# A change to a kernel

A Trainium2 kernel in Tile. Each change is traced through the code before it is run; then its result is given, and at the end why.

## The inputs

From the reference program:

~~~python
D_MODEL = 1024
BATCH = 1
SEQ = 1024
DEPTH = 1
MLA_HEADS = 8
QK_NOPE_DIM = 64
QK_ROPE_DIM = 32
QK_HEAD_DIM = QK_NOPE_DIM + QK_ROPE_DIM
V_HEAD_DIM = 64
Q_LORA_RANK = 384
KV_LORA_RANK = 256
ROPE_THETA = 10000.0
Q_BLOCK = 128
RWKV_HEADS = 8
RWKV_HEAD_DIM = 64
RWKV_DIM = RWKV_HEADS * RWKV_HEAD_DIM
DECAY_LORA = 64
AAA_LORA = 64
GATE_LORA = 128
GN_EPS = RWKV_HEAD_DIM * 1e-5
MLA_COLS = Q_LORA_RANK + KV_LORA_RANK + QK_ROPE_DIM
RWKV_COLS = 3 * RWKV_DIM + DECAY_LORA + AAA_LORA + GATE_LORA
GATE_COLS = 2 * D_MODEL
IN_COLS = MLA_COLS + RWKV_COLS + GATE_COLS
D_FF = 4 * D_MODEL
PLE_DIM = 256
RMS_EPS = 1e-6
kernel_name = "hybrid_mla_rwkv7_gated_block"
_first_inputs = setup_inputs
_narrow_inputs = setup_inputs
~~~

The reference program's inputs, by name, type and shape:

~~~text
x: float32 [1, 1024, 1024]
p: float32 [1, 1, 1024, 256]
positions: int32 [1, 1024]
g_mix: float32 [1, 1024]
w_in: float32 [1, 1024, 4512]
g_q_a: float32 [1, 384]
w_uq: float32 [1, 384, 768]
g_kv_a: float32 [1, 256]
w_ukv: float32 [1, 256, 1024]
w_o_mla: float32 [1, 512, 1024]
mu_rwkv: float32 [1, 1792]
w0: float32 [1, 512]
w2: float32 [1, 64, 512]
a0: float32 [1, 512]
a2: float32 [1, 64, 512]
g2: float32 [1, 128, 512]
k_k: float32 [1, 512]
k_a: float32 [1, 512]
r_k: float32 [1, 8, 64]
ln_x_w: float32 [1, 512]
ln_x_b: float32 [1, 512]
w_o_rwkv: float32 [1, 512, 1024]
w_out: float32 [1, 1024, 1024]
g_ffn: float32 [1, 1024]
w_ffn_up: float32 [1, 1024, 4096]
w_ffn_down: float32 [1, 4096, 1024]
g_ple: float32 [1, 1024]
w_ple_gate: float32 [1, 1024, 1024]
w_ple_proj: float32 [1, 256, 1024]
g_final: float32 [1024]
~~~

## The kernel

This version passes the check below. Parts that the changes do not touch are left out, as marked.

~~~python
import math
from contextlib import ExitStack
import numpy as np
import concourse.bass as bass
import concourse.tile as tile
from concourse import mybir
from concourse.masks import make_identity
from concourse._compat import with_exitstack
F32 = mybir.dt.float32
F32R = mybir.dt.float32r
BF16 = mybir.dt.bfloat16
I32 = mybir.dt.int32
AF = mybir.ActivationFunctionType
ALU = mybir.AluOpType
AX = mybir.AxisListType
PSUM = bass.MemoryType.PSUM
DRAM = bass.MemoryType.DRAM
P = 128
D = 1024
S = 1024
NB = D // P
H = 8
NOPE = 64
ROPE = 32
QKD = NOPE + ROPE
VD = 64
QR = 384
KVR = 256
RD = 512
MLA_COLS = QR + KVR + ROPE
RWKV_COLS = 3 * RD + 256
G0 = MLA_COLS + RWKV_COLS
DFF = 4096
PLE = 256
RMS_EPS = 1e-6
GN_EPS = 64 * 1e-5
EXPH = math.exp(-0.5)
CH = 64
NCH = S // CH
GT = 128
# ... lines 41 to 47 stand in the diff
T_PROJ = 4
EV = 2
ORDER = (0, 1, 2, 3)
V0 = 1
T_LEFT = 60
T_REST = 40
RV0 = 2
def rope_columns():
    f = (np.float32(10000.0) ** (-np.arange(16, dtype=np.float32) / np.float32(16))).astype(np.float32)
    p = np.arange(P)
    cos = p < 96
    sign = np.where(cos | (p % 32 >= 16), 1.0, -1.0)
    return np.stack([f[p % 16], sign, np.where(cos, math.pi / 2, 0.0)], 1).astype(np.float32)
@with_exitstack
def tile_block(
    ctx, tc, x, p, positions, g_mix, w_in, g_q_a, w_uq, g_kv_a, w_ukv, w_o_mla,
    mu_rwkv, w0, w2, a0, a2, g2, k_k, k_a, r_k, ln_x_w, ln_x_b, w_o_rwkv,
    w_out, g_ffn, w_ffn_up, w_ffn_down, g_ple, w_ple_gate, w_ple_proj, g_final, freq, out,
):
    nc = tc.nc
    V, A, T, G = nc.vector, nc.scalar, nc.tensor, nc.gpsimd
    names = iter(range(10**7))
    x, out = x[0], out[0]
    p = p[0, 0]
    w_in, w_uq, w_ukv, w_o_mla = w_in[0], w_uq[0], w_ukv[0], w_o_mla[0]
    w2, a2, g2, w_o_rwkv, w_out = w2[0], a2[0], g2[0], w_o_rwkv[0], w_out[0]
    w_up, w_down, w_pg, w_pp = w_ffn_up[0], w_ffn_down[0], w_ple_gate[0], w_ple_proj[0]
    cp = ctx.enter_context(tc.tile_pool(name="const", bufs=1))
    wp = ctx.enter_context(tc.tile_pool(name="wts", bufs=2))
    psq = {}
    LOH = (slice(0, 64), slice(64, 128))
    dp = ctx.enter_context(tc.tile_pool(name="scratch", bufs=1, space=DRAM))
    def nm(s):
        return f"{s}_{next(names)}"
    def pool(stack, name, space=None):
        kw = {} if space is None else {"space": space}
        return stack.enter_context(tc.tile_pool(name=name, bufs=1, reuse_waits="tile", **kw))
    def psd(shape=(P, 2, 512), s="psd"):
        return psq["p"].tile(list(shape), F32, tag="psd", bufs=psq["nd"], name=nm(s))
    def psa(shape=(P, 512), s="psa"):
        return psq["p"].tile(list(shape), F32, tag="psa", bufs=2, name=nm(s))
    def pss(shape=(P, 2, 512), s="pss"):
        return psq["p"].tile(list(shape), F32, tag="pss", bufs=2, name=nm(s))
    def scratch(shape, s):
        return dp.tile(list(shape), F32, tag=s, name=s)
    p0 = ctx.enter_context(ExitStack())
    psq["p"], psq["nd"] = pool(p0, "ps0", PSUM), 3
    def load_w(W, r0, kb, c0, cw):
        raw = wp.tile([P, kb, cw], F32, tag="wr", bufs=WR, name=nm("wr"))
        nc.sync.dma_start(raw, W[r0:r0 + kb * P, c0:c0 + cw].rearrange("(k q) c -> q k c", q=P))
        return raw
    col = {}
    def load_params(rows, q, name):
# ... lines 101 to 103 left out
        at = 0
        for key, ap, k in rows:
            if key == "r_k":
# ... lines 107 to 109 left out
            q.dma_start(prow[at:at + k], ap)
            col[key] = (pc, at)
            at += k
        return prow, pc, n
    def param_columns(prow, pc, n):
        ps = psa(s="pps")
        T.transpose(out=ps[:, :n], in_=prow, identity=ident[:n, :n])
        V.tensor_copy(pc, ps[:, :n])
    def pcol(name, j=0, n=1):
        pc, at = col[name]
        return pc[:, at + j:at + j + n]
    xst = ctx.enter_context(ExitStack())
    xp = pool(xst, "xslots")
    def xslot(i, dt=F32R, s="xs"):
        return xp.tile([P, S], dt, tag=f"x{i}", name=nm(s))
    s0 = ctx.enter_context(ExitStack())
    tp = pool(s0, "st0")
    def ta(s="ta"):
        return tp.tile([P, S], F32, tag="ta", bufs=13, name=nm(s))
    xts, kraw = [], []
    for tb in range(NB):
        xts.append(ta("xt"))
        nc.sync.dma_start(xts[tb], x[tb * P:(tb + 1) * P, :])
        if tb in (1, 3):
            kraw.append(load_w(w_in, 0, NB, MLA_COLS + RD + len(kraw) * P, P))
    ident = cp.tile([P, P], F32, name="ident")
    make_identity(nc, ident)
# ... lines 137 to 143 left out
    G.memset(cmask, 0.0)
    G.affine_select(out=cmask, in_=cmask, pattern=[[-1, P]], compare_op=ALU.is_ge, fill=NEG, base=0, channel_multiplier=1)
    m_incl = cp.tile([P, CH], F32, name="m_incl")
    m_strict = cp.tile([P, CH], F32, name="m_strict")
    for m, off in ((m_incl, 0), (m_strict, -1)):
        G.memset(m, 1.0)
        for h in range(2):
            r = slice(h * 64, h * 64 + 64)
            G.affine_select(out=m[r], in_=m[r], pattern=[[1, CH]], compare_op=ALU.is_ge, fill=0.0, base=off, channel_multiplier=-1)
# ... lines 153 to 159 left out
    ones = cp.tile([P, P], F32, name="ones")
    V.memset(ones, 1.0)
# ... lines 162 to 164 left out
    def rms_rstd(pool, ss, n, eps, w):
        v = pool.tile([P, w], F32, name=nm("rv"), tag=f"rv{w}")
        s = pool.tile([P, w], F32, name=nm("rs"), tag=f"rs{w}")
        r = pool.tile([P, w], F32, name=nm("rr"), tag=f"rr{w}")
        V.tensor_scalar(v, ss, 1.0 / n, eps, ALU.mult, ALU.add)
        A.activation(s, v, AF.Sqrt)
        V.reciprocal(r, s)
        V.tensor_tensor(s, r, r, ALU.mult)
        V.tensor_tensor(s, s, v, ALU.mult)
        V.tensor_scalar(s, s, -0.5, 1.5, ALU.mult, ALU.add)
        V.tensor_tensor(r, r, s, ALU.mult)
        return r
    def split_w(views, kb, m):
        wh = wp.tile([P, kb, m], F32R, tag="wh", bufs=2, name=nm("wh"))
        wl = wp.tile([P, kb, m], F32R, tag="wl", bufs=2, name=nm("wl"))
        for dst, src in views:
            A.copy(dst(wh), src)
            V.tensor_tensor(dst(wl), src, dst(wh).bitcast(F32), ALU.subtract)
        return wh, wl
    def mm_steps(acc, wh, wl, kb, rh, rl):
        for wt, rr in ((wh, (rh, rl)), (wl, (rh,))):
            for k in range(kb):
                for ri, r in enumerate(rr):
                    for h in range(2):
                        T.matmul(acc[:, h, :], lhsT=wt[:, k, :], rhs=r[k][:, h * 512:h * 512 + 512],
                                 start=wt is wh and k == 0 and ri == 0, stop=wt is wl and k == kb - 1)
                yield 0.43 * len(rr)
    def mm_cols(acc, wh, wl, kb, rh, rl, sl):
        for wt, rr in ((wh, (rh, rl)), (wl, (rh,))):
            for k in range(kb):
                for ri, r in enumerate(rr):
                    T.matmul(acc, lhsT=wt[:, k, :], rhs=r[k][:, sl], start=wt is wh and k == 0 and ri == 0, stop=wt is wl and k == kb - 1)
    def flat(t):
        return t.rearrange("q h c -> q (h c)")
    def dense(W, r0, kb, c0, ncols, rh, rl, evac, chunk=128, m0=0, hold=0, mid=None):
        held = []
        for c in range(c0, c0 + ncols, chunk):
            cw = min(chunk, c0 + ncols - c)
            raw = load_w(W, r0, kb, c, cw)
            for m in range(0, cw, P):
                wh, wl = split_w([(lambda t: t, raw[:, :, m:m + P])], kb, P)
                acc = psd()
                yield from mm_steps(acc, wh, wl, kb, rh, rl)
                held.append((m0 + (c - c0 + m) // P, acc))
                if len(held) == hold:
                    mid()
                if len(held) >= hold:
                    hold = 0
                    for e in held:
                        evac(*e)
                    held = []
    def run(g):
        for _ in g:
            pass
# ... lines 219 to 237 left out
    def col_stats(pool, sq, dst_ps, c):
        for tb in range(NB):
            T.matmul(dst_ps[:, tb * c[1] + c[0]:tb * c[1] + c[0] + 1], lhsT=sq[:, tb * P:(tb + 1) * P], rhs=ones[:, 0:1], start=True, stop=True)
    def bcast_tokens(pool, r, dst, i):
        ps = psa(s="rT")
        T.transpose(out=ps[:NB, :P], in_=r, identity=ident)
# ... lines 244 to 247 left out
    def sumsq_rstd(pool, tot, n, dst, i):
        st = psa(s="st")
        col_stats(pool, tot, st, (0, 1))
        bcast_tokens(pool, rms_rstd(pool, st[:, :NB], n, RMS_EPS, NB), dst, i)
    def add_square(tt, acc, i, b):
        if i == 0:
            acc[0] = tt("ssq")
            A.activation(acc[0], b, AF.Square)
        else:
            t = tt("sq")
            A.activation(t, b, AF.Square)
            V.tensor_tensor(acc[0], acc[0], t, ALU.add)
    def split_act(src, hi, lo, scale=None):
        if scale is None:
            A.copy(hi, src)
            V.tensor_tensor(lo, src, hi.bitcast(F32), ALU.subtract)
        else:
            A.activation(hi, src, AF.Copy, scale=scale)
            V.scalar_tensor_tensor(lo, src, scale, hi.bitcast(F32), ALU.mult, ALU.subtract)
# ... lines 267 to 281 left out
    prj_d = scratch([D, S], "prj_d")
# ... lines 283 to 291 left out
    with s0:
# ... lines 293 to 296 left out
        for q in range(4):
            two = range(2 * q, 2 * q + 2)
# ... lines 299 to 307 left out
            sl = slice(q * 256, q * 256 + 256)
            for f in range(0, NB, 2):
                pt = psa(s="xT")
# ... lines 311 to 334 left out
        ps = psa((P, 4, P), s="selps")
# ... lines 336 to 343 left out
        def evac_k(j, acc):
# ... lines 345 to 351 left out
            for h in range(2):
                hs = slice(h * 512, h * 512 + 512)
# ... lines 354 to 382 left out
        for which in range(3):
            for j in range(4):
                cs = slice(j * P, (j + 1) * P)
# ... lines 386 to 389 left out
                for h in range(2):
                    hs = slice(h * 512, h * 512 + 512)
# ... lines 392 to 427 left out
    with ExitStack() as wk:
# ... lines 429 to 431 left out
        def t4(s="t4"):
            return mp.tile([P, S], F32, tag="t4", bufs=2, name=nm(s))
# ... lines 434 to 453 left out
        def norm_latent(ms, n, g, i):
            rb = te("rb")
# ... lines 456 to 460 left out
        def kpe_raw():
            raw = load_w(w_in, 0, NB, QR + KVR, ROPE)
# ... lines 463 to 516 left out
        with ExitStack() as rg:
            ep = src["early"] = pool(rg, "early")
            def early(g):
                sw, k, a, e1, e2, ah = (t2k(n) for n in ("sw", "k", "a", "e1", "e2", "ah"))
# ... lines 521 to 533 left out
                for c in range(2):
                    ps = psa((P, 4, CH), s="L")
                    for j in range(4):
                        for h in range(2):
                            R = LOH[h]
# ... lines 539 to 543 left out
            def inverse(b):
# ... lines 545 to 548 left out
                X = ep.tile([P, 32, 32], F32, tag="X", bufs=1, name=nm("X"))
# ... lines 550 to 552 left out
                pr = ep.tile([P, 1024], F32, tag="prd", bufs=1, name=nm("prd"))
# ... lines 554 to 597 left out
        with ExitStack() as rg:
            kp = pool(rg, "late")
            def pre(g):
# ... lines 601 to 607 left out
                for h in range(2):
                    R = LOH[h]
# ... lines 610 to 618 left out
                for h in range(2):
                    R = LOH[h]
# ... lines 621 to 629 left out
                st = kp.tile([P, 8, 2, CH], F32, tag="st", bufs=2, name=nm("st"))
# ... lines 631 to 636 left out
                for c in range(2):
                    ar = kp.tile([P, 8, CH], F32, tag="ar", bufs=4, name=nm("ar"))
                    for h in range(2):
                        R, O = LOH[h], LOH[1 - h]
                        ps = psa((P, 4, P), s="sc")
# ... lines 642 to 649 left out
                return kp.tile([P, 2, 4, CH], F32, tag="W", bufs=2, name=nm("W"))
            def chain(ci):
                g, c = divmod(ci, 2)
                G_ = grp[g]
                q3, st, dc, ar = G_["q3"], G_["st"], G_["dc"], G_[c]
# ... lines 655 to 661 left out
                v, W = state["v"], state["W"]
                pv = psa((P, 4, CH), s="vT")
                for j in range(4):
                    for h in range(2):
                        R, O = LOH[h], LOH[1 - h]
# ... lines 667 to 676 left out
                for h in range(2):
                    R = LOH[h]
                    V.tensor_tensor(dt[R], W[R, h], dc[R, c:8:2].unsqueeze(2).to_broadcast([64, 4, CH]), ALU.mult)
                pc_ = psx.tile([P, 2, 4, CH], F32, tag="pc", bufs=1, name=nm("pc"))
                py = psx.tile([P, 4, CH], F32, tag="py", bufs=1, name=nm("py"))
# ... lines 682 to 686 left out
                for j in range(4):
                    for h in range(2):
                        R = LOH[h]
                        T.matmul(py[R, j, :], lhsT=q3[R, 2, 2 * j + c, :], rhs=W[R, h, j, :], start=j == 0, stop=False)
                yield 2
                for j in range(4):
                    for h in range(2):
                        R = LOH[h]
# ... lines 695 to 702 left out
                for h in range(2):
                    R = LOH[h]
# ... lines 705 to 721 left out
            def finish(g, yc, ys):
# ... lines 723 to 726 left out
                pt = psa((P, 4, 2, CH), s="yT")
                for j in range(4):
                    for cc in range(2):
                        for h in range(2):
                            R = LOH[h]
# ... lines 732 to 744 left out
            def recurrence():
                W = new_w()
# ... lines 747 to 763 left out
    with ExitStack() as rg:
        sp = pool(rg, "att")
        scale = QKD**-0.5
        N, R, X = slice(0, 64), slice(64, 96), slice(96, 128)
        def slot(i, dt=F32, s="slot"):
            return sp.tile([P, S], dt, tag=f"s{i}", name=nm(s))
# ... lines 770 to 806 left out
        with ExitStack() as pst:
# ... lines 808 to 822 left out
            def value_weights():
                views = []
                for k in range(2):
                    raw = load_w(w_ukv, k * P, 1, 0, H * 128).rearrange("q o (h c) -> q (o h) c", c=128)
# ... lines 827 to 831 left out
            def values(b0, b1, ps):
                for tb in range(b0, b1):
                    acc = ps()
                    n = 0
                    for k in range(2):
                        for a, b in ((ch, wv[0]), (cl, wv[0]), (ch, wv[1])):
                            T.matmul(acc, lhsT=a[k][:, tb * P:(tb + 1) * P], rhs=b[:, k, :], start=n == 0, stop=n == 5)
                            n += 1
                    A.copy(vt[tb // 2][:, tb % 2, :], acc)
# ... lines 841 to 843 left out
            def keys(h, ps):
                rv = load_w(w_ukv, 0, 2, h * P, 256).rearrange("q k (h c) -> q k h c", c=128)
                wh, wl = split_w([(lambda t, i=i: t[:, :, i * 64:i * 64 + 64], rv[:, :, i, 0:64]) for i in range(2)], 2, P)
                for b in range(2):
                    bs = slice(b * 512, b * 512 + 512)
                    acc = ps("kn")
                    mm_cols(acc, wh, wl, 2, ch, cl, bs)
                    for i in range(2):
                        k = kt[(h + i) % 4]
                        split_act(acc[i * 64:i * 64 + 64], k[0][N, bs], k[1][N, bs])
                    yield 1.3
            def queries(h, ps):
                if h % 2 == 0:
                    raw = wp.tile([P, 3, 2 * QKD], F32, tag="wr", bufs=WR, name=nm("uq"))
                    nc.sync.dma_start(raw, w_uq[:, h * QKD:(h + 2) * QKD].rearrange("(k q) c -> q k c", q=P))
                    uq[0] = raw
# ... lines 860 to 863 left out
                for b in range(2):
                    bs = slice(b * 512, b * 512 + 512)
                    acc = ps("qp")
                    mm_cols(acc, wh, wl, 3, qh, ql, bs)
                    split_act(acc[N], q[0][N, bs], q[1][N, bs], scale)
                    t1 = sp.tile([P, 512], F32, tag="t1", bufs=1, name=nm("t1"))
                    t2 = sp.tile([P, 512], F32, tag="t2", bufs=1, name=nm("t2"))
                    V.scalar_tensor_tensor(t1[R], acc[R], scale, tab[R, bs], ALU.mult, ALU.mult)
                    V.scalar_tensor_tensor(t2[R], acc[X], scale, tab[X, bs], ALU.mult, ALU.mult)
                    G.tensor_tensor(t1[R], t1[R], t2[R], ALU.add)
                    A.copy(q[0][R, bs], t1[R])
                    G.tensor_tensor(q[1][R, bs], t1[R], q[0][R, bs].bitcast(F32), ALU.subtract)
# ... lines 876 to 878 left out
            run(weave([(main, T_REST), (prep, 20)]))
            kt = [(xslot(8 + 2 * i, F32R, "kh"), xslot(9 + 2 * i, F32R, "kl")) for i in range(4)]
            split_act(kpe[0][R], kt[0][0][R], kt[0][1][R])
            A.copy(kt[1][0][R], kt[0][0][R])
            V.tensor_copy(kt[1][1][R], kt[0][1][R])
            run(keys(0, psv))
            run(values(V0, NB, psa_v))
            for i in range(2, 4):
                for a in range(2):
                    G.dma_start(kt[i][a][R], kt[0][a][R])
        pa = pool(rg, "psC", PSUM)
# ... lines 890 to 897 left out
        def front(h, q2):
            (qh_, ql_), (kh_, kl_) = qt[h], kt[h % 4]
            prs = []
            for i in range(2):
# ... lines 902 to 906 left out
                qs = slice(qb * P, (qb + 1) * P)
                sc = pa.tile([P, 2, 512], F32, tag="pss", bufs=2, name=nm("s"))
                for pi in range(pieces):
                    ks = slice(pi * w, pi * w + wc)
                    lastp = pi == pieces - 1
                    T.matmul(sc[:, pi, :wc], lhsT=qh_[0:96, qs], rhs=kh_[0:96, ks], start=True, stop=False)
                    T.matmul(sc[:, pi, :wc], lhsT=qh_[0:96, qs], rhs=kl_[0:96, ks], start=False, stop=False)
                    T.matmul(sc[:, pi, :wc], lhsT=ql_[0:96, qs], rhs=kh_[0:96, ks], start=False, stop=not lastp)
                    if lastp:
                        T.matmul(sc[:, pi, w - P:w], lhsT=identb, rhs=cmask, start=False, stop=True)
                nmx = sp.tile([P, 1], F32, tag="nmx", bufs=4, name=nm("nmx"))
                V.tensor_reduce(nmx, sc[:, :pieces, :w], AX.XY, ALU.max, negate=True)
                pr_t = slot((10, 11, 14, 15)[state["pr"] % 4], F32, "prob")
                state["pr"] += 1
                rs = sp.tile([P, 1], F32, tag="rs", bufs=4, name=nm("rs"))
                A.activation(pr_t[:, :n].rearrange("q (a b) -> q a b", a=pieces), sc[:, :pieces, :w], AF.Exp, bias=nmx, accum_out=rs)
                ri = sp.tile([P, 1], F32, tag="ri", bufs=4, name=nm("ri"))
                V.reciprocal(ri, rs)
                V.tensor_scalar(pr_t[:, :n], pr_t[:, :n], ri, None, ALU.mult)
                prs.append(pr_t)
                yield 0.17 * (qb + 1) + 0.1
            state["back"] = (h, q2, prs)
        def back(h, q2, prs):
            pr, hr = h // 2, slice(h % 2 * 64, h % 2 * 64 + 64)
            if h % 2 == 0 and q2 == ORDER[0]:
                oh[pr], ol[pr] = xslot(pr, F32R, "oh"), xslot(4 + pr, F32R, "ol")
            pts = []
            for i in range(2):
                qb = 2 * q2 + i
                pT = slot(12 + i, F32, "probT")
                for g in range((qb + 4) // 4):
                    nb = min(4, qb + 1 - 4 * g)
                    tp_ = ps1("pT", 2, "pT")
                    for b in range(nb):
                        T.transpose(out=tp_[:, b * P:(b + 1) * P], in_=prs[i][:, (4 * g + b) * P:(4 * g + b + 1) * P], identity=ident)
                    state["ev"] += 1
                    if state["ev"] % EV:
                        A.copy(pT[:, g * 512:g * 512 + nb * P], tp_[:, :nb * P])
                    else:
                        V.tensor_copy(pT[:, g * 512:g * 512 + nb * P], tp_[:, :nb * P])
                pts.append(pT)
                yield 0.1 * (qb + 1)
            po = ps1("po", 1, "po")
            for kb in range(2 * q2 + 2):
                for i in range(2):
                    qb = 2 * q2 + i
                    if kb <= qb:
                        T.matmul(po[i * 64:i * 64 + 64, 0:P], lhsT=vt[kb // 2][:, kb % 2, h * 64:h * 64 + 64],
                                 rhs=pts[i][:, kb * P:(kb + 1) * P], start=kb == 0, stop=kb == qb)
            for i in range(2):
                qb = 2 * q2 + i
                qs = slice(qb * P, (qb + 1) * P)
                split_act(po[i * 64:i * 64 + 64, 0:P], oh[pr][hr, qs], ol[pr][hr, qs])
# ... lines 960 to 966 left out
        state = {"pr": 0, "ev": 0, "back": None}
        for h in range(H):
            streams = [(attend(h), 12.0)]
            if h + 1 < H:
                streams.append((project(h + 1), T_PROJ))
            run(weave(streams))
        run(back(*state["back"]))
    with ExitStack() as rg:
        rp = pool(rg, "res")
        psd_stack = rg.enter_context(ExitStack())
        psq["p"], psq["nd"] = pool(psd_stack, "psD", PSUM), 3
        tmp = {}
        def t4(s="t4"):
            return tmp["p"].tile([P, S], F32, tag="t4", bufs=3, name=nm(s))
        def aslot(i, dt=F32R, s="as"):
            return rp.tile([P, S], dt, tag=f"a{i}", name=nm(s))
        def rslot(i, s):
            return rp.tile([P, S], F32, tag=f"r{i}", name=nm(s))
        mg = ExitStack()
        tmp["p"] = pool(mg, "mergetmp")
        def gate(m, acc, dst):
            t = t4("gate")
            nc.sync.dma_start(t, gate_d[m * P:(m + 1) * P, :])
            A.activation(t, t, AF.Sigmoid)
            V.tensor_tensor(dst, flat(acc), t, ALU.mult)
        bh, bl = [aslot(8 + i, F32R, "bh") for i in range(4)], [aslot(12 + i, F32R, "bl") for i in range(4)]
        for i in range(4):
            G.dma_start(bh[i], yb_d[0, i * P:(i + 1) * P, :])
            G.dma_start(bl[i], yb_d[1, i * P:(i + 1) * P, :])
        res = [rslot(i, "res") for i in range(NB)]
        run(dense(w_o_rwkv, 0, 4, 0, D, bh, bl, lambda m, acc: gate(8 + m, acc, res[m]), chunk=256))
        mh, ml = {}, {}
        def evac_a(m, acc):
            t = t4("mix")
            gate(m, acc, t)
            V.tensor_tensor(t, t, res[m], ALU.add)
            mh[m], ml[m] = aslot(2 * m, F32R, "mh"), aslot(2 * m + 1, F32R, "ml")
            split_act(t, mh[m], ml[m])
        run(dense(w_o_mla, 0, 4, 0, D, oh, ol, evac_a, chunk=256))
        for h in range(2):
            xts = []
            for i in range(4):
                xt = xslot(8 + h * 4 + i, F32, "xr")
                nc.sync.dma_start(xt, x[(h * 4 + i) * P:(h * 4 + i + 1) * P, :])
                xts.append(xt)
            for f in range(NB):
                pt = psa(s="xT")
# ... lines 1014 to 1023 stand in the diff
            for h in range(2):
                pt = psa(s="pT")
                for i in range(4):
# ... lines 1027 to 1045 stand in the diff
        def block(b, s):
            ts = []
            for at in range(4):
                kind, i = bslots[4 * b + at]
                ts.append((xslot if kind == "x" else aslot)(i, F32R, s).rearrange("q (j t) -> q j t", j=2))
            blocks[b] = (ts[:2], ts[2:])
# ... lines 1052 to 1076 stand in the diff
        AHEAD = 3
        count = [0]
        def split_product(src):
            tag = ("wh", "wl")[count[0] % 2]
            count[0] += 1
# ... lines 1082 to 1166 stand in the diff
                if i not in hid:
                    hid[i] = rslot(4 * (n % 2) + i, "hid").rearrange("q (a t) -> q a t", a=2)
                return hid[i]
            def relu2(h):
                A.activation(h, h, AF.Relu)
# ... lines 1172 to 1178 stand in the diff
                elif key == "p2":
                    V.tensor_tensor(h11, acc, h11, ALU.add)
                    relu2(h11)
# ... lines 1182 to 1209 stand in the diff
        def hidden_block(c, b):
            new = []
# ... lines 1212 to 1224 stand in the diff
            return (xslot if kind == "x" else aslot)(i, dt, s)
        def down_pair(c, mp):
# ... lines 1227 to 1282 stand in the diff
            prj[m] = xslot(12 + m, F32, "prj") if m < 4 else aslot(8 + m, F32, "prj")
            nc.sync.dma_start(prj[m], prj_d[m * P:(m + 1) * P, :])
        tot = aslot(9, F32, "tot")
        def evac_ple(m, acc, sl=slice(0, S)):
            r_ = res[m][:, sl]
            t = t4("pg")[:, sl]
            V.tensor_tensor(t, acc, rb2[:, sl], ALU.mult)
            A.activation(t, t, AF.Sigmoid)
            V.tensor_tensor(t, t, prj[m][:, sl], ALU.mult)
            V.tensor_tensor(r_, r_, t, ALU.add)
            if m == 0:
                A.activation(tot[:, sl], r_, AF.Square)
            else:
                t = t4("sqf")[:, sl]
                A.activation(t, r_, AF.Square)
                V.tensor_tensor(tot[:, sl], tot[:, sl], t, ALU.add)
# ... lines 1299 to 1305 stand in the diff
            raw = load_w(w_pg, 0, NB, m * P, P)
            wts[m] = [WG[2 * i + a](F32R, "wg").rearrange("q (k c) -> q k c", c=P) for a in range(2)]
            split_act(raw, *wts[m])
        rstd = {}
        def half_unit(m, h):
            acc = psq["p"].tile([P, 512], F32, tag="pb", bufs=6, name=nm("pb"))
            sl = slice(h * 512, h * 512 + 512)
            mm_cols(acc, *wts[m], NB, gh, gl, sl)
            evac_ple(m, acc, sl)
        def half_stats(h):
            st = psa(s="stf")
            for i in range(4):
                tb = h * 4 + i
                T.matmul(st[:, i:i + 1], lhsT=tot[:, tb * P:(tb + 1) * P], rhs=ones[:, 0:1], start=True, stop=True)
            rstd[h] = rms_rstd(rp, st[:, :4], D, RMS_EPS, 4)
        def finish(tb):
            o = xslot(12 + tb % 4, F32, "o")
            r = rstd[tb // 4][:, tb % 4:tb % 4 + 1]
            for g in range(2):
                acc = psq["p"].tile([P, 512], F32, tag="pb", bufs=6, name=nm("fin"))
                for i in range(4):
                    T.transpose(out=acc[:, i * P:(i + 1) * P], in_=res[g * 4 + i][:, tb * P:(tb + 1) * P], identity=ident)
                if g:
                    A.activation(o[:, 512:], acc, AF.Copy, scale=r)
                else:
                    V.tensor_scalar(o[:, :512], acc, r, None, ALU.mult)
            nc.sync.dma_start(out[tb * P:(tb + 1) * P, :], o)
        psd_stack.close()
        psq["p"] = pool(rg, "psE", PSUM)
        for m in range(FULL, NB):
            half_unit(m, 0)
        half_unit(FULL, 1)
        half_stats(0)
# ... lines 1339 to 1345 left out
        for tb in range(4, NB):
# ... lines 1347 to 1351 left out
def kernel(**inputs):
# ... lines 1353 to 1359 left out
    for name in _INS:
        a = _np.ascontiguousarray(inputs[name])
        arrays[f"in_{name}_dram"] = a
        args.append(nc.dram_tensor(f"in_{name}_dram", a.shape, _mybir.dt.from_np(a.dtype), kind="ExternalInput").ap())
    fr = rope_columns()
    arrays["in_freq_dram"] = fr
    args.append(nc.dram_tensor("in_freq_dram", fr.shape, _mybir.dt.from_np(fr.dtype), kind="ExternalInput").ap())
    for i, (shape, dtype) in enumerate(_OUTS):
        dt = _mybir.dt.from_np(_np.dtype(dtype))
        args.append(nc.dram_tensor(f"out_{i}_dram", shape, dt, kind="ExternalOutput").ap())
# ... lines 1370 to 1374 left out
~~~

## The check

Each version is built for the chip and then run in the instruction-level simulator with its race detector on. The run must end, and the outputs must be finite and agree with the reference within bounds. A version can fail by a data race, a semaphore race, a deadlock, NaN or inf, wrong values, a read of memory that it has not written, or a refusal by the build. The simulator fills memory that was never written with NaN and refuses most reads of bytes that still belong to an earlier tile. Tile gives a tile its slot at its first write; tiles of one tag take their slots in the order in which the code first writes them, while other ready work may be reordered; a deadlock over slots is found when the kernel is built.

## Change 1, to the kernel above

~~~diff
--- before.py
+++ after.py
@@ -41,7 +41,7 @@
 NG = S // GT
 MAGIC = 1.5 * 2.0**23
 NEG = -1e30
-WR = 3
+WR = 5
 T_EARLY = 203
 T_LATE = 600
 T_MAIN = 306
@@ -1014,10 +1014,10 @@
                 for i, xt in enumerate(xts):
                     T.transpose(out=pt[:, i * P:(i + 1) * P], in_=xt[:, f * P:(f + 1) * P], identity=ident)
                 A.copy(res[f][:, h * 512:h * 512 + 512], pt)
-        ph, pl = [xslot(8 + i, F32R, "ph") for i in range(2)], [xslot(10 + i, F32R, "pl") for i in range(2)]
+        ph, pl = [xslot(12 + i, F32R, "ph") for i in range(2)], [xslot(14 + i, F32R, "pl") for i in range(2)]
         pins = []
         for h in range(2):
-            pin = xslot(12 + h, F32, "pin").rearrange("q (b c) -> q b c", b=4)
+            pin = xslot(4 + h, F32, "pin").rearrange("q (b c) -> q b c", b=4)
             nc.sync.dma_start(pin, p[h * 512:h * 512 + 512].rearrange("(b q) c -> q b c", q=P))
             pins.append(pin)
         for f in range(2):
@@ -1027,19 +1027,33 @@
                     T.transpose(out=pt[:, i * P:(i + 1) * P], in_=pins[h][:, i, f * P:(f + 1) * P], identity=ident)
                 sl = slice(h * 512, h * 512 + 512)
                 split_act(pt, ph[f][:, sl], pl[f][:, sl])
+        pwh, pwl = [], []
+        for k in range(2):
+            raw = xslot(2 + k, F32, "pw")
+            nc.sync.dma_start(raw, w_pp[k * P:(k + 1) * P, :])
+            pwh.append(xslot(4 + k, F32R, "pwh"))
+            pwl.append(xslot(6 + k, F32R, "pwl"))
+            split_act(raw, pwh[k], pwl[k])
         ssq, ssq2, gh, gl = {}, {}, {}, {}
         def evac_out(m, acc):
             V.tensor_tensor(res[m], flat(acc), res[m], ALU.add)
             nc.sync.dma_start(res_d[m * P:(m + 1) * P, :], res[m])
             add_square(t4, ssq, m, res[m])
         run(dense(w_out, 0, NB, 0, D, mh, ml, evac_out))
-        rb = rp.tile([P, S], F32, name="rb")
-        sumsq_rstd(rp, ssq[0], D, rb, 2)
-        def evac_proj(m, acc):
-            t = t4("prj")
-            A.copy(t, flat(acc))
-            nc.sync.dma_start(prj_d[m * P:(m + 1) * P, :], t)
-        run(dense(w_pp, 0, 2, 0, D, ph, pl, evac_proj, chunk=512))
+        def row_sums_rstd(tot, n, dst):
+            st = psa(s="st")
+            col_stats(rp, tot, st, (0, 1))
+            r = rms_rstd(rp, st[:, :NB], n, RMS_EPS, NB)
+            dg = t4("dg")
+            V.tensor_tensor(dg.rearrange("q (b t) -> q b t", t=P), ident.unsqueeze(1).to_broadcast([P, NB, P]),
+                            r.unsqueeze(2).to_broadcast([P, NB, P]), ALU.mult)
+            for h in range(2):
+                hs = slice(h * 512, h * 512 + 512)
+                pt = psa(s="rb")
+                T.matmul(pt, lhsT=ones, rhs=dg[:, hs], start=True, stop=True)
+                A.copy(dst[:, hs], pt)
+        rb = aslot(11, F32, "rb")
+        row_sums_rstd(ssq[0], D, rb)
         B11, B21, B22, T1, T2, T3, T4 = range(7)
         bslots = [("x", i) for i in (*range(8), *range(12, 16))] + [("a", i) for i in range(16)]
         blocks = {}
@@ -1052,25 +1066,26 @@
             return blocks[b]
         def part(b, lo, j):
             return blocks[b][lo][j // 2][:, j % 2, :]
-        def load_pair(W, r0, c0):
+        def load_half(W, r0, c0, h):
             v = W[r0:r0 + 1024, c0:c0 + 256].rearrange("(j h q) c -> h q j c", h=2, q=P)
-            out = []
-            for h in range(2):
-                raw = wp.tile([P, 4, 256], F32, tag="wr", bufs=WR, name=nm("wr"))
-                nc.sync.dma_start(raw, v[h])
-                out.append(raw)
-            return out
-        sslot = [[8, 10], [9, 11]]
-        def pair_weights(raw, n):
-            k1, k2 = raw
-            a11, a21, a12, a22 = k1[:, :, 0:P], k1[:, :, P:256], k2[:, :, 0:P], k2[:, :, P:256]
-            t = [xslot(sslot[i][n % 2], F32, "sw").rearrange("q (a j c) -> q a j c", a=2, j=4) for i in range(2)]
-            s1, s2, s3, s4 = t[0][:, 0], t[1][:, 0], t[0][:, 1], t[1][:, 1]
-            G.tensor_tensor(s1, a21, a22, ALU.add)
-            G.tensor_tensor(s2, s1, a11, ALU.subtract)
-            G.tensor_tensor(s3, a11, a21, ALU.subtract)
-            G.tensor_tensor(s4, a12, s2, ALU.subtract)
-            return dict(p1=a11, p2=a12, p3=s4, p4=a22, p5=s1, p6=s2, p7=s3)
+            raw = wp.tile([P, 4, 256], F32, tag="wr", bufs=WR, name=nm("wr"))
+            nc.sync.dma_start(raw, v[h])
+            return raw
+        def duo_weights(raws):
+            t = [xslot(8 + i, F32, "sw").rearrange("q (a j c) -> q a j c", a=2, j=4) for i in range(4)]
+            al, sl = [], []
+            for n, (k1, k2) in enumerate(raws):
+                al.append((k1[:, :, 0:P], k1[:, :, P:256], k2[:, :, 0:P], k2[:, :, P:256]))
+                sl.append([t[i][:, n] for i in range(4)])
+            for (a11, a21, a12, a22), (s1, s2, s3, s4) in zip(al, sl):
+                G.tensor_tensor(s1, a21, a22, ALU.add)
+            for (a11, a21, a12, a22), (s1, s2, s3, s4) in zip(al, sl):
+                G.tensor_tensor(s2, s1, a11, ALU.subtract)
+            for (a11, a21, a12, a22), (s1, s2, s3, s4) in zip(al, sl):
+                G.tensor_tensor(s3, a11, a21, ALU.subtract)
+            for (a11, a21, a12, a22), (s1, s2, s3, s4) in zip(al, sl):
+                G.tensor_tensor(s4, a12, s2, ALU.subtract)
+            return [dict(p1=a[0], p2=a[2], p3=s[3], p4=a[3], p5=s[0], p6=s[1], p7=s[2]) for a, s in zip(al, sl)]
         PRODUCT = dict(p1=(B11, "X", True), p2=(B21, "Z", True), p3=(B22, "Y", False), p4=(T4, "X", False),
                        p5=(T1, "Y", True), p6=(T2, "X", False), p7=(T3, "X", False))
         LAST = {"X": "p4", "Y": "p3", "Z": "p2"}
@@ -1082,85 +1097,122 @@
             w = wp.tile([P, 2, 4, P], F32R, tag=tag, bufs=2, name=nm("sw"))
             split_act(src, w[:, 0], w[:, 1])
             return w
-        todo = []
+        todo, ready = [], {}
+        SEQ = ("p1", "p5", "p2", "p6", "p7", "p3", "p4")
         def stream(pairs):
-            order = [(n, key) for key in ("p1", "p5", "p2", "p6", "p7", "p4", "p3") for n in range(2)]
-            for n in range(2, len(pairs) + 1):
-                for key, at in (("p1", n), ("p4", n - 1), ("p5", n), ("p3", n - 1), ("p6", n), ("p2", n), ("p7", n)):
-                    if 2 <= at < len(pairs):
-                        order.append((at, key))
-            raws, lefts, split = {}, {}, {}
-            def need(at):
-                if at < len(pairs) and at not in raws:
-                    raws[at] = load_pair(*pairs[at]["w"])
+            order = [(d + n, key) for d in range(0, len(pairs), 2) for key in SEQ for n in range(2)]
+            raws, lefts, split, accs = {}, {}, {}, {}
+            credit = 0.0
+            def load(d, n, h):
+                if 2 * d + n < len(pairs):
+                    raws[2 * d + n, h] = load_half(*pairs[2 * d + n]["w"], h)
+            def sums(d):
+                if 2 * d < len(pairs):
+                    two = (2 * d, 2 * d + 1)
+                    lefts.update(zip(two, duo_weights([[raws.pop((at, h)) for h in range(2)] for at in two])))
             def prepare(i):
                 if i < len(order):
                     at, key = order[i]
-                    if at not in lefts:
-                        need(at)
-                        lefts[at] = pair_weights(raws[at], at)
-                        need(at + 1)
                     split[i] = split_product(lefts[at][key])
+            def ensure(i):
+                if i < len(order):
+                    f = ready.pop(PRODUCT[order[i][1]][0], None)
+                    if f:
+                        f()
+            for n in range(2):
+                for h in range(2):
+                    load(0, n, h)
+            sums(0)
+            yield
+            ensure(0)
             for i in range(AHEAD):
                 prepare(i)
-            accs = {}
             for i, (at, key) in enumerate(order):
+                d, pos = divmod(i, 14)
+                ensure(i + 2)
+                if pos == 2:
+                    load(d + 1, 0, 1)
+                if pos == 3:
+                    load(d + 1, 0, 0)
+                    load(d + 1, 1, 0)
+                if pos == 10:
+                    load(d + 1, 1, 1)
+                    sums(d + 1)
+                prepare(i + AHEAD)
                 pr = pairs[at]
-                prepare(i + AHEAD)
                 b, bank, start = PRODUCT[key]
                 if start:
-                    accs[at, bank] = psq["p"].tile([P, 512], F32, tag=f"ps{bank}", bufs=2, name=nm(f"ps{bank}"))
+                    accs[at, bank] = psq["p"].tile([P, 512], F32, tag=f"ps{bank}", bufs=3 if bank == "X" else 2, name=nm(f"ps{bank}"))
                 acc, w = accs[at, bank], split.pop(i)
                 steps = [(wl_, j, xl_) for wl_, xs in ((0, (0, 1)), (1, (0,))) for j in range(4) for xl_ in xs]
                 for s, (wl_, j, xl_) in enumerate(steps):
                     T.matmul(acc, lhsT=w[:, wl_, j, :], rhs=part(b, xl_, j), start=start and s == 0,
                              stop=key == LAST[bank] and s == len(steps) - 1, skip_group_check=True)
-                pr["evac"](key, acc, accs.get((at, "Y")))
+                pr["evac"](key, acc)
                 if "after" in pr:
                     pr["after"](key)
-                if todo:
+                credit = credit + PACE if todo else 1.0
+                if todo and credit >= 1.0:
                     todo.pop(0)()
-                if key == LAST[bank]:
-                    del accs[at, bank]
-        mg.close()
-        psd_stack.close()
-        psf = rg.enter_context(ExitStack())
-        psq["p"] = pool(psf, "psF", PSUM)
+                    credit -= 1.0
+        PACE = 0.64
         ff = ExitStack()
-        sp = pool(ff, "ffn")
+        def mixer_pool():
+            if "ffn" not in tmp:
+                mg.close()
+                tmp["ffn"] = pool(ff, "ffn")
+            return tmp["ffn"]
         H0, H1 = slice(0, 512), slice(512, 1024)
         def norm(f):
             V.scalar_tensor_tensor(res[f], res[f], pcol("g_ffn", f), rb, ALU.mult, ALU.mult)
         def put(b, j, src):
             split_act(src, part(b, 0, j), part(b, 1, j))
-        tt = [xslot(12 + i, F32, "bt").rearrange("q (a t) -> q a t", a=2) for i in range(4)]
-        t1, t3 = [tt[j // 2][:, j % 2] for j in range(4)], [tt[2 + j // 2][:, j % 2] for j in range(4)]
-        for b in (B11, T1, T2, B21, T3, T4):
-            block(b, "xb")
         def put2(b, src):
             for a in range(2):
                 split_act(src[a], blocks[b][0][a], blocks[b][1][a])
-        for j in range(4):
-            norm(2 * j)
-            put(B11, j, res[2 * j][:, H0])
-        for j in range(4):
-            V.tensor_tensor(t1[j], res[2 * j][:, H1], res[2 * j][:, H0], ALU.subtract)
-        put2(T1, tt[:2])
-        for j in range(4):
-            norm(2 * j + 1)
-            put(B21, j, res[2 * j + 1][:, H0])
-        for j in range(4):
-            V.tensor_tensor(t1[j], res[2 * j + 1][:, H1], t1[j], ALU.subtract)
-        put2(T2, tt[:2])
-        for j in range(4):
-            V.tensor_tensor(t3[j], res[2 * j + 1][:, H1], res[2 * j][:, H1], ALU.subtract)
-        put2(T3, tt[2:])
-        for j in range(4):
-            V.tensor_tensor(t1[j], res[2 * j + 1][:, H0], t1[j], ALU.subtract)
-        put2(T4, tt[:2])
-        block(B22, "xb")
-        for j in range(4):
-            put(B22, j, res[2 * j + 1][:, H1])
+        tt = []
+        def t2(s):
+            return t4(s).rearrange("q (a t) -> q a t", a=2)
+        def make_b11():
+            block(B11, "xb")
+            for j in range(4):
+                norm(2 * j)
+                put(B11, j, res[2 * j][:, H0])
+        def make_t1():
+            block(T1, "xb")
+            tt.extend(t2("bt") for _ in range(2))
+            for j in range(4):
+                V.tensor_tensor(tt[j // 2][:, j % 2], res[2 * j][:, H1], res[2 * j][:, H0], ALU.subtract)
+            put2(T1, tt)
+        def make_b21():
+            block(B21, "xb")
+            for j in range(4):
+                norm(2 * j + 1)
+                put(B21, j, res[2 * j + 1][:, H0])
+        def make_t2():
+            block(T2, "xb")
+            for j in range(4):
+                t = tt[j // 2][:, j % 2]
+                V.tensor_tensor(t, res[2 * j + 1][:, H1], t, ALU.subtract)
+            put2(T2, tt)
+        def make_t3():
+            block(T3, "xb")
+            for a in range(2):
+                t = t2("bt")
+                for j in range(2 * a, 2 * a + 2):
+                    V.tensor_tensor(t[:, j % 2], res[2 * j + 1][:, H1], res[2 * j][:, H1], ALU.subtract)
+                split_act(t, blocks[T3][0][a], blocks[T3][1][a])
+        def make_b22():
+            block(B22, "xb")
+            for j in range(4):
+                put(B22, j, res[2 * j + 1][:, H1])
+        def make_t4():
+            block(T4, "xb")
+            for j in range(4):
+                t = tt[j // 2][:, j % 2]
+                V.tensor_tensor(t, res[2 * j + 1][:, H0], t, ALU.subtract)
+            put2(T4, tt)
+        ready.update({B11: make_b11, T1: make_t1, B21: make_b21, T2: make_t2, T3: make_t3, B22: make_b22, T4: make_t4})
         def up_pair(n):
             hid = {}
             def out(i):
@@ -1172,7 +1224,7 @@
                 A.activation(h, h, AF.Square)
             def store(b, t):
                 nc.sync.dma_start(hid_d[n, b], t)
-            def evac(key, acc, y):
+            def evac(key, acc):
                 h11, h12 = (out(0)[:, i] for i in range(2))
                 if key == "p1":
                     A.copy(h11, acc)
@@ -1182,28 +1234,28 @@
                     store(B11, h11)
                 elif key == "p6":
                     A.copy(h12, acc)
+                elif key == "p5":
+                    A.copy(out(1)[:, 1], acc)
                 elif key == "p7":
                     h22 = out(1)[:, 1]
-                    A.copy(h22, acc)
-                    V.tensor_tensor(h22, y, h22, ALU.add)
+                    V.tensor_tensor(h22, acc, h22, ALU.add)
                     relu2(h22)
                     store(B22, h22)
-                elif key == "p4":
-                    h21 = out(1)[:, 0]
-                    A.activation(h21, acc, AF.Relu)
-                    A.activation(h21, h21, AF.Square)
-                    store(B21, h21)
                 elif key == "p3":
                     V.tensor_tensor(h12, acc, h12, ALU.add)
                     relu2(h12)
-                    h21, h22 = (out(1)[:, i] for i in range(2))
-                    a, b = out(2), out(3)
+                    h22, a, b = out(1)[:, 1], out(2), out(3)
                     V.tensor_tensor(a[:, 0], h12, h11, ALU.subtract)
                     store(T1, a[:, 0])
                     V.tensor_tensor(b[:, 0], h22, a[:, 0], ALU.subtract)
                     store(T2, b[:, 0])
                     V.tensor_tensor(a[:, 1], h22, h12, ALU.subtract)
                     store(T3, a[:, 1])
+                elif key == "p4":
+                    h21, b = out(1)[:, 0], out(3)
+                    A.activation(h21, acc, AF.Relu)
+                    A.activation(h21, h21, AF.Square)
+                    store(B21, h21)
                     V.tensor_tensor(b[:, 1], h21, b[:, 0], ALU.subtract)
                     store(T4, b[:, 1])
             return evac
@@ -1212,13 +1264,14 @@
             def half(a):
                 if not new:
                     new.extend(block(b, "hb"))
-                raw = sp.tile([P, 2, 512], F32, tag="braw", bufs=3, name=nm("braw"))
+                raw = mixer_pool().tile([P, 2, 512], F32, tag="braw", bufs=3, name=nm("braw"))
                 nc.sync.dma_start(raw, hid_d[4 * c + 2 * a:4 * c + 2 * a + 2, b].rearrange("j q t -> q j t"))
                 split_act(raw, new[0][a], new[1][a])
             todo.extend((lambda: half(0), lambda: half(1)))
+        RES = (0, 1, 4, 5, 2, 3, 6, 7)
         def res_load(ms):
             for m in ms:
-                res[m] = rslot(m, "res")
+                res[m] = rslot(RES[m], "res")
                 nc.sync.dma_start(res[m], res_d[m * P:(m + 1) * P, :])
         def bslot(b, at, dt, s):
             kind, i = bslots[4 * b + at]
@@ -1227,56 +1280,70 @@
             a, b = 2 * mp, 2 * mp + 1
             def plus(dst, acc):
                 V.tensor_tensor(dst, acc, dst, ALU.add)
-            def evac(key, acc, y):
+            def evac(key, acc):
                 if key in ("p1", "p2"):
                     plus(res[a][:, H0], acc)
-                elif key == "p6":
+                elif key in ("p6", "p3"):
                     plus(res[a][:, H1], acc)
-                elif key == "p7":
+                elif key in ("p5", "p7"):
                     plus(res[b][:, H1], acc)
-                    plus(res[b][:, H1], y)
                 elif key == "p4":
                     plus(res[b][:, H0], acc)
-                elif key == "p3":
-                    plus(res[a][:, H1], acc)
             return evac
         def refill(c):
             def after(key):
                 hidden_block(c, PRODUCT[key][0])
-                if c == 0 and key == "p2":
-                    res_load(range(4))
                 if c == 0 and key == "p3":
-                    res_load(range(4, 8))
+                    res_load((0, 2))
+                if c == 0 and key == "p4":
+                    res_load((1, 3, 4, 5, 6, 7))
             return after
         GS = (B11, B11, T1, T1, T2, T2, B21, B21)
         def final(m):
             gh[m], gl[m] = (bslot(GS[m], 2 * (m % 2) + i, F32R, "g") for i in range(2))
             split_act(res[m], gh[m], gl[m], pcol("g_ple", m))
         def square(m):
-            add_square(lambda s: aslot(10 if s == "ssq" else 11, F32, s), ssq2, m, res[m])
-        def closing(key):
-            at = PRODUCT[key][0]
-            for m in range(6):
-                if GS[m] == at:
-                    final(m)
-            if at == T3:
-                for m in range(6):
-                    square(m)
-            if key == "p3":
-                for m in (7, 6):
+            add_square(lambda s: mixer_pool().tile([P, S], F32, tag="braw", bufs=3, name=nm(s)), ssq2, m, res[m])
+        CLOSE = dict(p1=(0, 1), p5=(2, 3))
+        def closing(n):
+            def after(key):
+                ms = (6 + 0 if n else 4,) if key == "p3" else (7 if n else 5,) if key == "p4" else CLOSE.get(key, ()) if n else ()
+                for m in ms:
                     final(m)
                     square(m)
+            return after
         pairs = [dict(w=(w_up, 0, n * 256), evac=up_pair(n)) for n in range(16)]
         pairs[-1]["after"] = refill(0)
         for c in range(4):
             pairs += [dict(w=(w_down, c * 1024, mp * 256), evac=down_pair(c, mp)) for mp in range(4)]
-            pairs[-1]["after"] = refill(c + 1) if c < 3 else closing
-        stream(pairs)
-        ff.close()
+            if c < 3:
+                pairs[-1]["after"] = refill(c + 1)
+            else:
+                pairs[-2]["after"], pairs[-1]["after"] = closing(0), closing(1)
+        mixer = stream(pairs)
+        next(mixer)
+        for m in range(NB):
+            acc = psd()
+            cs = slice(m * P, (m + 1) * P)
+            for i, (wt, xt) in enumerate([(w, x_) for w, xs in ((pwh, (ph, pl)), (pwl, (ph,))) for x_ in xs]):
+                for k in range(2):
+                    for h in range(2):
+                        T.matmul(acc[:, h, :], lhsT=wt[k][:, cs], rhs=xt[k][:, h * 512:h * 512 + 512],
+                                 start=i == 0 and k == 0, stop=i == 2 and k == 1)
+            t = aslot(12 + m % 4, F32, "prj")
+            A.copy(t, flat(acc))
+            nc.sync.dma_start(prj_d[m * P:(m + 1) * P, :], t)
+        psd_stack.close()
+        psf = rg.enter_context(ExitStack())
+        psq["p"] = pool(psf, "psF", PSUM)
+        run(mixer)
         psf.close()
         psd_stack = rg.enter_context(ExitStack())
         psq["p"], psq["nd"] = pool(psd_stack, "psG", PSUM), 3
-        tmp["p"] = pool(rg, "pletmp")
+        def ple_stats():
+            sumsq_rstd(rp, ssq2[0], D, rb2, 3)
+            ff.close()
+            tmp["p"] = pool(rg, "pletmp")
         rb2 = aslot(8, F32, "rb2")
         prj = {}
         for m in range(NB):
@@ -1299,7 +1366,7 @@
             A.activation(r_, r_, AF.Copy, scale=pcol("g_fin", m))
         FULL = 5
         run(dense(w_pg, 0, NB, 0, FULL * P, gh, gl, lambda m, acc: evac_ple(m, flat(acc)), hold=2,
-                  mid=lambda: sumsq_rstd(rp, ssq2[0], D, rb2, 3)))
+                  mid=ple_stats))
         wts = {}
         WG = [lambda dt, s, i=i: (xslot if i < 12 else aslot)(i if i < 12 else i - 2, dt, s) for i in range(8, 14)]
         for i, m in enumerate(range(FULL, NB)):
~~~

### Trace

1. Hunks, in order.
- `WR = 3` becomes 5: tag `wr` in pool `wts`.
- `ph`/`pl` move to x12..x15 and `pin` to x4, x5.
- `w_pp` goes through x2, x3 into `pwh` (x4, x5) and `pwl` (x6, x7).
- `rb` leaves its own `rp` tile for a11, and `row_sums_rstd` builds it with a ones matmul into `psa`.
- `load_half`/`duo_weights` replace the pair loader; sums sit in x8..x11.
- `stream` becomes a generator over duos, with lazy block builders in `ready`. Tag `psX` gets 3 buffers.
- The up and down evacuations are reordered, `res` slots are permuted by `RES`, and closing squares use tag `braw`.
- The projection runs between `next(mixer)` and `run(mixer)`, and `ple_stats` closes `ff`.

2. Space. A `wr` tile is at most 4096 bytes (8·128·4, 4·256·4 or 1024·4).
- wr 5·4096 = 20480.
- wh and wl 4·4096 = 16384.
- x0..x15 65536.
- a0..a15 65536.
- r0..r7 32768.
- `t4` 3·4096 = 12288.

The sum is 212992 bytes, plus constants. The earlier sum was 208896 plus constants: wr falls by 8192 and the `rb` tile adds 4096. The Trainium skill's SBUF page gives 224 KiB (229376) physically active and about 208 KiB (212992) after the descriptor scratch. The new total is inside the SRAM but above that rounded figure by the constants. How much scratch this build reserves is not printed, since the lines constructing `nc` are left out. This stays an open risk of a build refusal.

3. x-slot reuse. `oh`/`ol` fill x0..x7 until `dense(w_o_mla...)`. The x reload uses x8..x15. `pin` on x4, x5 comes after the `ol` readers in code, and `pwh` on x4, x5 comes after the transposes that read `pins`. `ph`/`pl` on x12..x15 follow the transposes of `xr`. Does a later first write precede an earlier reader? Each new write depends on the release, and every old reader is already written above it. Closed.

4. `row_sums_rstd`. `dg[p, b*128+t] = ident[p,t]*r[p,b]`. A matmul with `lhsT=ones` sums over partitions, so every output row holds `r[t,b]` at column b·128+t, which is the wanted broadcast. Each half writes 512 fp32, one bank, with start and stop. `A.copy(dst[:, hs], pt)` writes both halves of `rb`. a11 held an `ml` tile whose last reader is `dense(w_out...)`, written before. The two broadcast operands have matching shapes [128, 8, 128].

5. Lazy blocks. The index map gives B11 x0..3, B21 x4..7, B22 x12..15, T1 a0..3, T2 a4..7, T3 a8..11 and T4 a12..15. The order is p1, p5, p2, p6, p7, p3, p4, hence B11, T1, B21, T2, T3, B22, T4.
- `ensure(0)` makes B11 before trip 0. Trip i then calls `ensure(i + 2)`: trip 0 makes T1 (index 2), trip 2 makes B21 and trip 10 makes T4 (index 12). Each precedes its first matmul.
- Could T3 overwrite `rb` in a11? `norm` reads `rb` last in `make_b21`, earlier than `make_t3`.
- `prj` staging in a12..a15 precedes T4, and `ph`/`pl` are read by the projection before `run(mixer)` makes B22.

6. `t4` rotation. `tt` holds two of three buffers from T1 to T4. T3 takes the third twice, and its first tile is consumed by `split_act` before the second is written. The old `ssq` and `dg` tiles have no reader left by then. T2 = H1(odd) − T1 and T4 = B21 − T2, the values formed before. No cycle over slots appears.

7. Does the five-deep `wr` ring deadlock? The first duo holds four tiles. At pos 2 `load(d+1,0,1)` takes the fifth. At pos 3 two loads need both first halves, read by the sums and by p1, which are already issued. At pos 10 `load(d+1,1,1)` needs a second half; for pair 0 its last reader is p4 at index 12, prepared at trip 9. `prepare(i + AHEAD)` at trip 10 issues index 13, freeing the other second half for the next duo's pos 2. `sums(d+1)` reuses x8..x11 at pos 10; the last sum-fed split is p3, index 11, prepared at trip 8. The ring turns over without a wait on later code.

8. PSUM. psF takes 3 + 2 + 2 = 7 banks; psD takes 3·2 + 2 = 8. Bank X for one pair starts at p1 and adds p6, p7, p4. Y starts at p5 and adds p3. Each pair has its own tiles, so no `first_mm` clears another open group. The PSUM page allows a synchronised mid-group read, and the tile dependencies supply it.

9. Values. Up: h12 = (p1+p6) + (p5+p3), h22 = (p1+p6+p7) + p5 saved earlier, h21 = p1+p6+p7+p4. These equal the earlier results. `out(1)[:, 1]` is written by p5 before p7 reads it. Down: p5 and p7 both add into `res[b]` H1, and p6 and p3 into `res[a]` H1, again the same sums.

10. `res` reload. Pair 14 uses r0..3 and pair 15 r4..7. After pair 15's p3, m0 goes to r0 and m2 to r4, both `out(0)` tiles whose last reads are in the p3 evacuations. The rest load after pair 15's p4. Does p4 touch `out(0)`? The slices taken at the top of `evac` emit no instruction. Closed by the p4 branch using only `out(1)` and `out(3)`.

11. Pacing. Refill halves are queued at odd positions from pos 1. Seven blocks need 14 halves; block k must be in before next-duo pos 2k. About 1 + 0.64(13 + 2k) pops are available: 9 for k = 0 (2 needed), about 17 for k = 6 (14 needed). No matmul reads an old block.

12. Closing. m0..m3 are complete before the last duo. `final(4)` and `final(6)` follow p3, and 5 and 7 follow p4, when all four adds are done. Their T2 and B21 slots were last read at p6 and p2. `square(0)` comes first, so `ssq2[0]` exists. `hold=2` calls `ple_stats` before any `evac_ple`, so `tmp["p"]` is the open pool by then.

13. Weighing. Orders, slots, banks and values all close. The riskiest new access is the pos 10 `wr` load, closed by `prepare(i + AHEAD)` having issued p4 at trip 9. The one unclosed item is space: 212992 bytes plus constants, against a figure given only as about 208 KiB. The ring is arranged for exactly five tiles, and `rb` and `prj` were moved into existing slots, which fits a layout that was budgeted. A pass is forecast by a narrow margin, with a build refusal as the alternative.

Verdict before the run: it passes the check (chance of passing: 60 in 100).

### Result

The version passed the check. It also gave the right result on a Trainium2 chip.

## Why change 1 passed

A near version read memory that it had not written, or went out of bounds:

~~~text
RuntimeError: Attempt to read data for sbuf tensor hb_2112_12723 (id: 1592) accessed memory that's potentially conflicting with
  - xb_1773_10237 (line 982, id: 1301)
~~~

From that version to this one:

~~~diff
--- before.py
+++ after.py
@@ -1152,5 +1152,5 @@
                 if "after" in pr:
                     pr["after"](key)
-                credit = min(credit + PACE, 1.0)
+                credit = credit + PACE if todo else 1.0
                 if todo and credit >= 1.0:
                     todo.pop(0)()
~~~

The place most easily broken is the refill of the hidden blocks. `half(0)` replaces all four tiles of `blocks[b]`, but each half writes only its own two. A matmul that reaches `part(b, x, 2)` before `half(1)` has been popped reads tiles that nothing has written. From the code, block k (order B11, T1, B21, T2, T3, B22, T4) needs 2k+2 pops before position 2k of the next duo.

`credit = credit + PACE if todo else 1.0` keeps the fraction left after each pop. Starting from 1.0, nine pops fall by position 13, and the fourteenth falls at position 7 of the next duo. T4's second half is therefore written before p4 at position 12.

The near version's `min(credit + PACE, 1.0)` discards the excess over 1.0: after a pop, 0.64, then 1.0 and a pop, so one pop every two trips. Seven fall by position 13 and 7+k before block k's turn. That is enough up to k=5. For k=6 it gives 13 of 14, so T4 has its new tiles with the second half unwritten. The message, an `hb` read conflicting with an `xb` tile, matches a first refill over the original blocks. That the block is T4 is likely; the message does not name it. The rule comes from the code's own counts and from the message.

The trace in hindsight. Step 11 decides it: its pop count, 9 for k=0 and about 17 for k=6 against 14, recounts correctly and covers the line that the near version breaks. Step 13 nevertheless ranked the `wr` load at position 10 as the riskiest access; the near run shows the refill pacing was the thinner margin.

Step 12 is false in "5 and 7 follow p4, when all four adds are done": `res[b]` gets three adds (p5, p7, p4); only `res[a]` gets four (p1, p2, p6, p3). The order still holds.

The space doubt of step 2, 212992 bytes plus constants, rested on the left-out lines that build `nc`; the result settles that the build accepts it.

To carry over. When refills are paced by a credit counter, count the pops by hand up to the last block's first read, and check whether the counter keeps or discards its fraction. A tile list swapped in by the first half makes a late second half a read of unwritten tiles.
